# A change to a kernel

A Trainium2 kernel in raw Bass. Each change is traced through the code before it is run; then its result is given, and at the end why.

## The inputs

From the reference program:

~~~python
D_MODEL = 1024
BATCH = 1
SEQ = 1024
DEPTH = 2
DEC_BATCH = 8
DEC_SEQ = 4
PAST_LEN = 4096
PAGE_SIZE = 128
N_MIXERS = 2
N_ATTN_LAYERS = (DEPTH + 1) // 2
N_MLSTM_LAYERS = DEPTH // 2
N_META = 16
EPS = 1e-6
ATT_HEADS = 16
ATT_KV_HEADS = 4
ATT_GROUP = ATT_HEADS // ATT_KV_HEADS
ATT_HEAD_DIM = D_MODEL // ATT_HEADS
WINDOW = 128
ATT_BLOCK = 128
NUM_BUCKETS = 32
MAX_DISTANCE = 128
ML_HEADS = 4
ML_DK = (D_MODEL // 2) // ML_HEADS
ML_DV = D_MODEL // ML_HEADS
ML_CHUNK = 64
GATE_SOFTCAP = 15.0
D_FF = 4 * D_MODEL
kernel_name = "hybrid_swa_sink_mlstm_decoder_step"
~~~

The reference program's inputs, by name, type and shape:

~~~text
x_prompt: float32 [1, 1024, 1024]
x_sample: float32 [8, 4, 1024]
cache_k: float32 [1, 8, 128, 4, 64]
cache_v: float32 [1, 8, 128, 4, 64]
state_C: float32 [1, 8, 4, 128, 256]
state_n: float32 [1, 8, 4, 128]
state_m: float32 [1, 8, 4]
meta_tokens: float32 [16, 1024]
rel_table: float32 [32, 16]
norm_mix: float32 [2, 1024]
norm_mlp: float32 [2, 1024]
attn_w_qkv: float32 [1, 1024, 1536]
attn_q_norm: float32 [1, 64]
attn_k_norm: float32 [1, 64]
attn_sinks: float32 [1, 16]
attn_w_o: float32 [1, 1024, 1024]
mlstm_w_in: float32 [1, 1024, 3072]
mlstm_w_gate: float32 [1, 1024, 8]
mlstm_b_gate: float32 [1, 8]
mlstm_out_norm: float32 [1, 1024]
mlstm_w_out: float32 [1, 1024, 1024]
mlp_w_up: float32 [2, 1024, 4096]
mlp_w_down: float32 [2, 4096, 1024]
~~~

## The kernel

This version passes the check below. Parts that the changes do not touch are left out, as marked.

~~~python
from contextlib import ExitStack
import numpy as np
import concourse.bass as bass
from concourse import mybir
F32 = mybir.dt.float32
F32R = mybir.dt.float32r
ACT = mybir.ActivationFunctionType
ALU = mybir.AluOpType
AX = mybir.AxisListType.X
P = 128
D = 1024
KC = D // P
SEQ, META, NB, NS = 1024, 16, 8, 4
SAMPLE = NB * NS
BLK = 128
NBLK = SEQ // BLK
COL_S = SEQ
COL_M = SEQ + SAMPLE
T = SEQ + SAMPLE + META
TG = 358
TP = 3 * TG
TG1 = COL_M // 3
TILES = NBLK + 1
LAST = SAMPLE + META
EPS = 1e-6
QH, KH, HD, WIN = 16, 4, 64, 128
# ... lines 27 to 32 left out
BUCKETS, MAX_DISTANCE = 32, 128
LINE = 384
# ... lines 35 to 56 left out
def is_down(u):
    for u0 in (U_MLP0, U_MLP1):
        if u0 <= u < u0 + 8 * SLICES:
            return (u - u0) % 8 >= 4
    return False
def shape_constants():
# ... lines 63 to 71 left out
    js, ts = j % SAMPLE, t[:, :SAMPLE]
# ... lines 73 to 75 left out
def bucket_constant():
    out = np.zeros((BUCKETS + 1, LINE), np.float32)
    exact = BUCKETS // 2
    for e in range(LINE):
# ... lines 80 to 99 left out
def build(nc, a, out, scratch):
    with ExitStack() as ctx:
# ... lines 102 to 109 left out
        BUF = 4320
# ... lines 111 to 115 left out
        h_hi = at("h_hi", R1, [P, KC, TP], F32R)
        h_lo = at("h_lo", R2, [P, KC, TP], F32R)
# ... lines 118 to 123 left out
        hsq_hi = at("hsq_hi", R4, [P, TP], F32R)
        hsq_f = at("hsq_f", R4 + BUF, [P, TP])
        hsq_lo = at("hsq_lo", R4 + BUF, [P, TP], F32R)
# ... lines 127 to 133 left out
        v_tok = at("v_tok", R0 + 8608, [P, TILES, KH * HD])
        bias = at("bias", R0 + 8608 + 9216, [P, QH, 2 * BLK])
        v_meta = at("v_meta", R0 + 8608 + 9216 + 16384, [META, KH * HD])
# ... lines 137 to 142 left out
        sinks = at("sinks", at_c + 160, [P, QH])
        nsinks = at("nsinks", at_c + 224, [P, QH])
# ... lines 145 to 151 left out
        ps = ctx.enter_context(nc.psum_tensor("ps", [P, 8, 512], F32))
# ... lines 153 to 164 left out
        x_by_act, x_by_dve = sem("x_by_act"), sem("x_by_dve")
        raw_in = [sem("raw_in0"), sem("raw_in1")]
        w_hi_ready, w_lo_ready = sem("w_hi_ready"), sem("w_lo_ready")
        out_ready = sem("out_ready")
        out_free = sem("out_free")
# ... lines 170 to 173 left out
        head_sq, head_lo = sem("head_sq"), sem("head_lo")
        qk_sum, qk_ln, qk_rstd, qk_normed = sem("qk_sum"), sem("qk_ln"), sem("qk_rstd"), sem("qk_normed")
        vt_ready, v_taken = sem("vt_ready"), sem("v_taken")
        up_done, act_split, sq_done = sem("up_done"), sem("act_split"), sem("sq_done")
        line_out = sem("line_out")
        cache_t, cache_c, stored = sem("cache_t"), sem("cache_c"), sem("stored")
# ... lines 180 to 186 stand in the diff
            if down:
                return raw_k4[:, slot, :, 256 * j:256 * j + 256]
            return raw_k8[:, slot, :, 128 * j:128 * j + 128]
# ... lines 190 to 196 stand in the diff
                                 ACT.Copy).then_inc(w_hi_ready, 1)
        def split_lo(dve, slot, rslot, j, down, hi_wait):
            dve.wait_ge(w_hi_ready, hi_wait)
            nc.vector.tensor_tensor(unit_view(w_lo, slot, down), raw_unit(j, rslot, down),
# ... lines 201 to 208 stand in the diff
                split_lo(dve, u % 4, (u // 2) % 2, u % 2, is_down(u), u + 1)
        def out_banks(n):
            return 3 * (n % 2)
        def chunk_mms(slot, k, kc, cols, bank, hi, lo, k_of, start, stop, w=TG):
# ... lines 213 to 235 left out
        def pe_unit(pe, u, n, hi, lo, sides=None, first_norm=None, side_at=(2, 4, 6), w=TG):
            pe.wait_ge(w_lo_ready, u + 1)
            if n >= 2:
                pe.wait_ge(out_free, n - 1)
            for k in range(KC):
                if first_norm is not None:
                    pe.wait_ge(norm_lo, KC * first_norm + k + 1)
                if sides and k in side_at:
                    sides(side_at.index(k))
                last = chunk_mms(u % 4, k, 8, slice(0, P), out_banks(n), hi, lo, k, k == 0, k == KC - 1, w)
# ... lines 246 to 255 stand in the diff
        def norm_lo_dve(dve, m, f, x, h_hi, h_lo):
            dve.wait_ge(norm_hi, KC * m + f + 1)
            t = norm_cols(m)
            nc.vector.scalar_tensor_tensor(out=h_lo[:, f, t], in0=x[:, f, t], scalar=gains[:, gain_of[m], f:f + 1],
                                           in1=h_hi[:, f, t].bitcast(F32), op0=ALU.mult, op1=ALU.subtract
                                           ).then_inc(norm_lo, 1)
        def norm_acc_dve(dve, m, f):
            dve.wait_ge(norm_sq, KC * m + f + 1)
            if f >= 2:
                dve.wait_ge(norm_acc, (KC - 1) * m + f - 1)
            first = sq[0] if f == 1 else acc
            t = norm_cols(m)
            nc.vector.tensor_tensor(acc[:, t], first[:, t], sq[f % 2][:, t], ALU.add).then_inc(norm_acc, 1)
        def norm_pe(pe, m, g):
            pe.wait_ge(norm_acc, (KC - 1) * (m + 1))
            if g == 2:
                pe.wait_ge(norm_ln, 3 * m + 1)
            w = TG1 if m == 3 else TG
            nc.tensor.matmul(ps[:, 6 + g % 2, 0:w], ones, acc[:, g * w:g * w + w], start=True, stop=True
                             ).then_inc(norm_summed, 1)
# ... lines 276 to 283 left out
        def times_rstd(dst, n, scale=1.0, rows=slice(0, P), w=TG):
            r = rstd[rows, :, :] if w == TG else rstd1(rows)
            nc.vector.scalar_tensor_tensor(out=dst, in0=ps[rows, out_banks(n):out_banks(n) + 3, 0:w], scalar=scale,
                                           in1=r, op0=ALU.mult, op1=ALU.mult
                                           ).then_inc(out_free, 1)
        def x_rows(c):
            return BLK if c < NBLK else LAST
# ... lines 291 to 298 left out
        def load_x(sp):
            for c in range(TILES):
                if c < NBLK:
                    sp.dma_start(x_tok[:, c, :], a["x_prompt"][0, c * P:c * P + P, :]).then_inc(x_in[c], 16)
                else:
                    sp.dma_start(x_tok[0:SAMPLE, c, :], a["x_sample"].rearrange("b s d -> (b s) d")
                                 ).then_inc(x_in[c], 16)
                    sp.dma_start(x_tok[SAMPLE:LAST, c, :], a["meta_tokens"]).then_inc(x_in[c], 16)
        def x_tile_wait(eng, c):
            eng.wait_ge(x_in[c], 16 if c < NBLK else 32)
        def load_pe(pe):
            pe.wait_ge(ident_in, 16)
            for c in range(TILES):
                x_tile_wait(pe, c)
                n = x_rows(c)
                for half in range(2):
                    i = 2 * c + half
                    if i >= 8:
                        pe.wait_ge((x_by_act, x_by_dve)[half], (i - 8) // 2 + 1)
# ... lines 318 to 321 left out
                    last.then_inc(xt_ready, 1)
        def take_x(eng, c, half):
            n = x_rows(c)
# ... lines 325 to 331 stand in the diff
                dst = raw_k8[:, r % 2, :, :].rearrange("p k (c g d) -> p k c g d", c=2, g=2)
                for g in range(2):
                    for c in range(2):
                        c0 = gp * 512 + g * 256 + (i + c) * HD
# ... lines 336 to 342 stand in the diff
            for gp in range(2):
                for g in range(2):
                    sp.dma_start(raw_k8[HD * g:HD * g + HD, r % 2, 4 * gp:4 * gp + 4, :],
                                 w[gp, g][:, :, c0:c0 + 256]).then_inc(raw_in[r % 2], 16)
        def load_cols(sp, w, r, c0):
            sp.dma_start(raw_k8[:, r % 2, :, :],
                         w.rearrange("(k p) n -> p k n", p=P)[:, :, c0:c0 + 256]).then_inc(raw_in[r % 2], 16)
        V_UNITS, K_UNITS = 2, 2
        def qk_dst(u):
            c = u - V_UNITS
# ... lines 353 to 355 left out
        def qkv_side_pe(pe, u, g):
            s = 3 * u + g
            if s >= 2:
                t = s - 2
                pe.wait_ge(v_taken, t + 1) if t < 3 * V_UNITS else pe.wait_ge(qk_ln, t + 1 - 3 * V_UNITS)
            elif s == 0:
                pe.wait_ge(norm_ln, 3)
            if u >= V_UNITS:
                pe.wait_ge(head_lo, u - V_UNITS + 1)
                o = ps[:, side_bank(s), 0:TG]
                nc.tensor.matmul(o, head_ones_r[:, :], hsq_hi[:, g * TG:g * TG + TG], start=True, stop=False)
                nc.tensor.matmul(o, head_ones_r[:, :], hsq_lo[:, g * TG:g * TG + TG], start=False, stop=True
                                 ).then_inc(qk_sum, 1)
            else:
                pe.wait_ge(out_free, u + 1)
                src = vT[u]
                for t in range(4 * g, min(4 * g + 4, TILES)):
                    n = x_rows(t)
                    last = nc.tensor.transpose(ps[0:n, side_bank(s), (t % 4) * P:(t % 4) * P + P],
                                               src[:, t * P:t * P + n], ident)
                last.then_inc(vt_ready, 1)
        def qkv_pe(pe):
# ... lines 378 to 388 stand in the diff
                act.wait_ge(qk_sum, s + 1)
                if u > V_UNITS:
                    act.wait_ge(qk_normed, s - 2)
                nc.scalar.activation(head_rstd[:, g, :], ps[:, side_bank(3 * u + g), 0:TG], ACT.Ln,
                                     scale=1.0 / HD, bias=eps[:, 0:1]).then_inc(qk_ln, 1)
                act.wait_ge(qk_ln, s + 1)
                nc.scalar.activation(head_rstd[:, g, :], head_rstd[:, g, :], ACT.Exp, scale=-0.5
                                     ).then_inc(qk_rstd, 1)
        def qkv_act(act):
            for u in range(12):
                split_hi_static(act, u + AHEAD)
                if u == 0:
                    norm_rstd_act(act, 0)
                elif u > V_UNITS:
                    qkv_side_act(act, u - 1)
                if u == V_UNITS:
                    act.wait_ge(ident_in, 16)
                    nc.scalar.activation(head_ones_r[:, :], head_ones, ACT.Copy)
                    act.wait_ge(vt_ready, 3 * V_UNITS)
                if u >= V_UNITS:
                    act.wait_ge(out_free, u + 1)
                    if u > V_UNITS:
# ... lines 411 to 417 stand in the diff
                    gain = 1 if u < V_UNITS + K_UNITS else 0
                    dve.wait_ge(qk_rstd, 3 * (u - V_UNITS) + g + 1)
                    d = qk_dst(u)[:, g * TG:g * TG + TG]
                    nc.vector.scalar_tensor_tensor(out=d, in0=d, scalar=qk_gain[:, gain:gain + 1],
                                                   in1=head_rstd[:, g, :], op0=ALU.mult, op1=ALU.mult
                                                   ).then_inc(qk_normed, 1)
                else:
                    dve.wait_ge(vt_ready, 3 * u + g + 1)
                    if u == 0 and g == 0:
                        dve.wait_ge(x_saved, 16)
                        dve.wait_ge(norm_sq, KC)
                    n, tiles = (P, 4) if g < 2 else (LAST, 1)
                    nc.vector.tensor_copy(
# ... lines 431 to 449 stand in the diff
                for gp in range(2):
                    last = nc.tensor.transpose(ps[0:n, 4 + j, gp * P:gp * P + P], kn[:, gp, t * P:t * P + n], ident)
                last.then_inc(cache_t, 1)
        def caches_dve(dve):
            for j, (t, n) in enumerate(cache_src):
                dve.wait_ge(cache_t, j + 1)
                nc.vector.tensor_copy(tokout[j][0:n, :], ps[0:n, 4 + j, 0:256]).then_inc(cache_c, 1)
        def caches_v(sp):
# ... lines 458 to 460 left out
            sp.wait_ge(v_taken, 6)
            sp.dma_start(out[3][0, 0].rearrange("s h d -> s (h d)"), v_tok[:, NBLK - 1, :]).then_inc(kv_out, 16)
            for b in range(NB):
                sp.dma_start(out[5][0, b, WIN - NS:WIN].rearrange("s h d -> s (h d)"),
                               v_tok[NS * b:NS * b + NS, NBLK, :]).then_inc(kv_out, 16)
# ... lines 466 to 471 left out
        rel_ext = at("rel_ext", R4 + 2 * BUF, [BUCKETS + 1, QH])
        bucket = at("bucket", R4 + 2 * BUF + 64, [BUCKETS + 1, LINE])
        line = at("line", R0 + 35232, [QH, LINE])
        s_bias = at("s_bias", R1, [P, WIN + NS])
        line_in, line_mm, line_c = sem("line_in"), sem("line_mm"), sem("line_c")
        bias_in = sem("bias_in")
        rel_one = sem("rel_one")
        def bias_pool(pool):
            pool.dma_start(bucket[:, :], a["buckets"]).then_inc(line_in, 16)
            pool.dma_start(rel_ext[0:BUCKETS, :], a["rel_table"]).then_inc(line_in, 16)
        def line_src(base, dims):
            return bass.AP(scratch["line"].tensor, base, dims)
        def line_write(sp):
            sp.wait_ge(line_c, 1)
            sp.dma_start(scratch["line"][:, :, :], line[:, :].unsqueeze(1).to_broadcast([QH, BLK, LINE])
                         ).then_inc(line_out, 16)
        def bias_read(sp):
# ... lines 489 to 492 left out
            for s in range(4):
                gp, ip = divmod(s, 2)
                for par in range(2):
                    sp.dma_start(bias[:, 4 * s + 2 * par:4 * s + 2 * par + 2, :],
                                   line_src((8 * gp + 4 * par + 2 * ip) * BLK * LINE + BLK - 1,
                                            [[LINE - 1, P], [BLK * LINE, 2], [1, 2 * BLK]])
# ... lines 499 to 514 left out
        o_hi_done, o_taken, vmeta_done = sem("o_hi_done"), sem("o_taken"), sem("vmeta_done")
# ... lines 516 to 545 left out
        def att_transpose_pe(pe, n):
# ... lines 547 to 550 left out
            for k in range(4):
                bank = 4 + k // 2
                for part, (c0, nk) in enumerate(((k0, npk), (BLK, nq))):
                    if nk:
                        o = ps[0:nk, bank, (k % 2) * 2 * BLK + part * BLK:][:, 0:nq]
                        last = nc.tensor.transpose(o, prob[p_buf(n)][0:nq, k, c0:c0 + nk],
                                                   ident[0:nq, 0:nq])
            last.then_inc(t_done, 1)
        def att_values_pe(pe, n):
# ... lines 560 to 565 left out
            for i in range(2):
                for part, (t, nk) in enumerate(((pt, npk), (b - 1 if b else None, nq))):
                    for par in range(2):
                        cols = slice((2 * gp + par) * HD, (2 * gp + par) * HD + HD)
                        o = ps[HD * par:HD * par + HD, 6 + n % 2, BLK * i:BLK * i + nq]
                        v = v_tok[:, t, cols] if t is not None else v_meta[:, cols]
                        if nk:
                            last = nc.tensor.matmul(o, v, probT[0:nk, 2 * par + i, part, 0:nq],
                                                    start=part == 0 or npk == 0, stop=part == 1)
            last.then_inc(pv_done, 1)
        def att_pe(pe):
# ... lines 577 to 585 stand in the diff
                if n >= LAG:
                    att_transpose_pe(pe, n - LAG)
                if n == 1:
                    caches_pe(pe)
                if NG <= n < NG + 2:
                    turn_k_pe(pe, 2 * (n - NG))
                    turn_k_pe(pe, 2 * (n - NG) + 1)
                if n == NG + 2:
# ... lines 594 to 599 stand in the diff
            (qc, nq), (pc, _, npk), k0, k1, step = block_of(n)
            b3 = p_buf(n)
            st = stat[0:nq, b3, :, :]
# ... lines 603 to 605 left out
            elif n == 2:
                dve.wait_ge(qk_sum, 30)
# ... lines 608 to 664 left out
        def att_o_dve(dve, n):
# ... lines 666 to 669 left out
            nc.vector.tensor_tensor(lo, src, hi.bitcast(F32), ALU.subtract).then_inc(o_taken, 1)
        def att_act(act):
            for n in range(NG + LAG):
                if n >= LAG:
# ... lines 674 to 696 stand in the diff
                    att_o_dve(dve, n - LAG - 1)
            sample_softmax_dve(dve)
            sample_scale_dve(dve)
        SK = WIN + SAMPLE
# ... lines 701 to 704 left out
        pnT = at("pnT", R1 + 544 + 24576, [SAMPLE, 4, P])
# ... lines 706 to 711 left out
        small += [(s_sink[64 * half:64 * half + 64, 0:1],
                   bass.AP(a["attn_sinks"].tensor, 0, [[1, QH], [0, NS], [1, 1]])) for half in range(2)]
# ... lines 714 to 718 left out
        def sample_loads(sp):
# ... lines 720 to 723 left out
            for half in range(2):
                sp.dma_start(s_bias[64 * half:64 * half + 64, :],
                               line_src(BLK - 1, [[BLK * LINE, QH], [LINE - 1, NS], [1, WIN + NS]])
# ... lines 727 to 740 left out
        def turn_k_pe(pe, j):
# ... lines 742 to 744 left out
            elif j == 2:
# ... lines 746 to 771 left out
        def sample_scores_pe(pe):
# ... lines 773 to 775 left out
            for t in range(4):
                for c, ncol, keys in ((0, WIN, lambda gp, b: kcT[:, gp, b, :]),
                                      (WIN, SAMPLE, lambda gp, b: kn[:, gp, COL_S:COL_M])):
                    for gp in range(2):
                        for half in range(2):
                            b = 2 * t + half
                            c0 = 256 * (t % 2) + c
                            o = ps[64 * half:64 * half + 64, 2 + t // 2, c0:c0 + ncol]
# ... lines 784 to 811 left out
        def sample_turn_pe(pe):
# ... lines 813 to 815 left out
            for t in range(4):
                last = nc.tensor.transpose(ps[0:SAMPLE, 6, P * t:P * t + P], s_prob[:, t, WIN:SK], ident)
            last.then_inc(s_turns, 1)
        def sample_copy_dve(dve):
            dve.wait_ge(s_turns, 6)
            nc.vector.tensor_copy(pnT[:, :, :], ps[0:SAMPLE, 6, :].rearrange("p (t r) -> p t r", t=4)
# ... lines 822 to 826 left out
        def sample_values_pe(pe):
            pe.wait_ge(sp_copied, 2)
            own = pnT[:, :, :].rearrange("p t (h r) -> p t h r", h=2)
            for gp in range(2):
                cols = slice(P * gp, P * gp + P)
                nc.tensor.matmul(ps[:, 6, 256 * gp:256 * gp + 256], v_tok[0:SAMPLE, NBLK, cols],
# ... lines 833 to 849 left out
        def sample_o_dve(dve):
            for k in range(4):
                src, hi, lo = sample_o(k % 2, k // 2)
                dve.wait_ge(so_hi, 2 * (k // 2) + 2)
                nc.vector.tensor_tensor(lo, src, hi.bitcast(F32), ALU.subtract).then_inc(so_lo, 1)
        def add_x_dve(dve, n, f, x, m):
            dve.wait_ge(out_ready, n + 1)
            view, w = (grp1, TG1) if m == 3 else (grp, TG)
            nc.vector.tensor_tensor(view(x[:, f, :]), view(x[:, f, :]), ps[:, out_banks(n):out_banks(n) + 3, 0:w],
                                    ALU.add).then_inc(out_free, 1)
# ... lines 860 to 876 left out
        def wo_pe(pe):
# ... lines 878 to 889 left out
            for c in range(2, KC):
                pe_unit(pe, U_WO + c, N_WO + c, o_hi, o_lo)
        def project_act(act, u0, n0, m, x, h_hi):
            for c in range(KC):
                split_hi_static(act, u0 + c + AHEAD)
                act.wait_ge(out_free, n0 + c + 1)
                norm_act(act, m, c, x, h_hi)
        def project_dve(dve, u0, n0, m, x, h_hi, h_lo):
            for c in range(KC):
                split_lo_static(dve, u0 + c + AHEAD)
                if c >= 2:
                    norm_acc_dve(dve, m, c - 1)
                dve.wait_ge(x_back[c], 32)
                add_x_dve(dve, n0 + c, c, x, m)
            norm_acc_dve(dve, m, KC - 1)
            dve.wait_ge(out_ready, n0 + KC)
            for c in range(KC):
                norm_lo_dve(dve, m, c, x, h_hi, h_lo)
        def mlp_slice_sp(sp, layer, u0, i):
# ... lines 909 to 911 left out
            for j in range(4):
                slot = (r0 + j) % 2
                sp.wait_ge(w_lo_ready, i * 8 + (2 * (r0 + j) - 2))
                if j < 2:
                    src = up[:, :, bass.ds(i * 512 + 256 * j, 256)]
                    sp.dma_start(raw_k8[:, slot, :, :], src).then_inc(raw_in[slot], 16)
                else:
                    src = down[:, bass.ds(i * 4, 4), 512 * (j - 2):512 * (j - 2) + 512]
                    sp.dma_start(raw_k4[:, slot, :, :], src).then_inc(raw_in[slot], 16)
        def local_outs(j):
            return j + 1 if j < 4 else 2 * j - 2
        def mlp_raw_wait(u0, i, j):
            r = u0 // 2 + j // 2
            base = raw_target(u0 // 2 + (j // 2) % 2 - 2)
            return r % 2, i * 32 + (base + 16 * (j // 4 + 1))
        def mlp_split_hi(act, u0, n0, i, j):
            jj = j + AHEAD
            rslot, rwait = mlp_raw_wait(u0, i, jj)
            done = (n0 - 1, n0)[j] if j < 2 else n0 + local_outs(j - 2)
            split_hi(act, (u0 + jj) % 4, rslot, jj % 2, 4 <= jj < 8, rwait, i * 12 + done)
# ... lines 932 to 936 left out
        def mlp_slice_act(act, layer, u0, n0, i, prefetch=8, norm=None):
            ups = 4 * SLICES * layer
            t, _, _ = mlp_cols(layer)
            for j in range(8):
                if j < prefetch:
                    mlp_split_hi(act, u0, n0, i, j)
                if j < 4:
                    act.wait_ge(out_free, i * 12 + (n0 + j + 1))
                    nc.scalar.activation(act_hi[:, j, t], relu[j % 2][:, t], ACT.Square).then_inc(up_done, 1)
                elif norm:
                    for o in (2 * j - 8, 2 * j - 7):
                        act.wait_ge(out_free, i * 12 + (n0 + 5 + o))
                        if o == 0:
                            act.wait_ge(act_split, i * 4 + (ups + 4))
                        norm_act(act, norm[0], o, norm[1], norm[2])
        def mlp_slice_dve(dve, layer, u0, n0, i, x, prefetch=8, norm=None):
# ... lines 953 to 955 left out
            for j in range(8):
                if j < prefetch:
                    mlp_split_lo(dve, u0, i, j)
                if j < 4:
                    n = n0 + j
                    dve.wait_ge(out_ready, i * 12 + (n + 1))
                    nc.vector.scalar_tensor_tensor(out=view(relu[j % 2][:, :]),
                                                   in0=ps[:, out_banks(n):out_banks(n) + 3, 0:w], scalar=0.0,
                                                   in1=r, op0=ALU.max, op1=ALU.mult
                                                   ).then_inc(out_free, 1)
                    dve.wait_ge(out_free, i * 12 + (n + 1))
# ... lines 967 to 972 left out
                    nc.vector.tensor_tensor(act_lo[:, j, t], relu_sq[:, t], act_hi[:, j, t].bitcast(F32),
                                            ALU.subtract).then_inc(act_split, 1)
                else:
                    for o in (2 * j - 8, 2 * j - 7):
                        n = n0 + 4 + o
                        dve.wait_ge(out_ready, i * 12 + (n + 1))
                        dve.wait_ge(out_free, i * 12 + (n0 + o - 7))
                        nc.vector.tensor_tensor(view(x[:, o, :]), view(x[:, o, :]),
                                                ps[:, out_banks(n):out_banks(n) + 3, 0:w], ALU.add
                                                ).then_inc(out_free, 1)
                        if norm and o:
                            if o >= 2:
                                norm_acc_dve(dve, norm[0], o - 1)
                            norm_lo_dve(dve, norm[0], o - 1, *norm[1:])
            if norm:
                norm_acc_dve(dve, norm[0], KC - 1)
                norm_lo_dve(dve, norm[0], KC - 1, *norm[1:])
        def mlp_slice_pe(pe, layer, u0, n0, i, h_hi, h_lo):
            ups = 4 * SLICES * layer
            _, w, _ = mlp_cols(layer)
            for j in range(8):
                pe.wait_ge(w_lo_ready, i * 8 + (u0 + j + 1))
                slot = (u0 + j) % 4
                deep, hi, lo = (8, h_hi, h_lo) if j < 4 else (4, act_hi, act_lo)
                for c in range(1 if j < 4 else 2):
                    o = j if j < 4 else 4 + 2 * (j - 4) + c
                    pe.wait_ge(out_free, i * 12 + (n0 + o - 1))
# ... lines 1000 to 1015 left out
        u_s = at("u_s", R0 + 8 * ROWB, [MH, SAMPLE])
# ... lines 1017 to 1036 left out
        sw_s = at("sw_s", R4 + 4096, [P, SAMPLE])
# ... lines 1038 to 1042 left out
        qz = at("qz", R2 + 10240, [P, MH, NB, SAMPLE])
        y_s = at("y_s", R2 + 14336, [P, DV])
        y_gs = at("y_gs", R2 + 15360, [P, KC, SAMPLE])
# ... lines 1046 to 1056 left out
        dec_s = at("dec_s", at_c + 352 + 512, [P, SAMPLE])
        w_s = at("w_s", at_c + 352 + 640, [P, MH, SAMPLE])
# ... lines 1059 to 1092 left out
        def gates_pool(pool):
            pool.wait_ge(out_free, N_IN)
# ... lines 1095 to 1102 left out
        def gates_pe(pe):
            n = N_IN
            pe.wait_ge(wg_split, 1)
            pe.wait_ge(out_free, n - 1)
# ... lines 1107 to 1117 left out
        def gates_act1(act):
            act.wait_ge(gate_dve, 1)
            act.wait_ge(out_free, N_IN + 1)
# ... lines 1121 to 1128 left out
        def gates_dve(dve):
# ... lines 1130 to 1135 left out
            nc.vector.tensor_tensor(grp(t_f[:, :]), ps[64:64 + MH, out_banks(N_IN):out_banks(N_IN) + 3, 0:TG],
                                    rstd[64:64 + MH, :, :], ALU.mult).then_inc(out_free, 1)
# ... lines 1138 to 1197 left out
        def s_loads(sp):
# ... lines 1199 to 1204 left out
            sp.dma_start(dec_s[:, :], line_src(COL_S, [[TP, MH], [0, SAMPLE], [1, SAMPLE]])).then_inc(s_in, 16)
# ... lines 1206 to 1235 left out
        def in_side_pe(pe, vc, g):
# ... lines 1237 to 1243 left out
            pe.wait_ge(out_free, N_IN + 1 + 8 + vc + 1)
# ... lines 1245 to 1253 left out
        def s_prep_pe(pe):
            pe.wait_ge(out_free, N_IN + 1 + 8)
# ... lines 1256 to 1271 left out
        def s_prep_dve(dve):
# ... lines 1273 to 1276 left out
            nc.vector.tensor_tensor(sw_s[:, :], ps[:, 7, P:P + SAMPLE], dec_s[:, :], ALU.mult).then_inc(s_prep, 1)
# ... lines 1278 to 1287 left out
        def in_side_dve(dve, vc):
            if vc == 0:
                dve.wait_ge(gate_act, 4)
                dve.wait_ge(stored, 16 * 2)
                nc.vector.memset(v[SAMPLE:64, NBLK, :, :], 0.0).then_inc(v_ones, 1)
# ... lines 1293 to 1305 left out
        def in_act(act):
            for c in range(24):
# ... lines 1308 to 1318 left out
                if c >= 16:
                    act.wait_ge(out_free, N_IN + c + 2)
# ... lines 1321 to 1378 left out
        def hview(bank, n, rows=P):
# ... lines 1380 to 1407 left out
        def outputs_pe(pe, c):
            pe.wait_ge(qs_ready, c)
            if c == 1:
                pe.wait_ge(out_free, N_OUT)
# ... lines 1412 to 1424 left out
        def states_pe(pe, c):
            pe.wait_ge(kts_ready, c + 1)
            rows, t = (slice(SAMPLE, LAST), NBLK) if c == 0 else (slice(0, P), c - 1)
            if c == 0:
                pe.wait_ge(out_free, N_OUT - 1)
# ... lines 1430 to 1440 left out
        def chunks_pe(pe):
            keys_pe(pe, 1)
            for c in range(1, TILES):
                outputs_pe(pe, c)
                if c < NBLK:
                    scores_pe(pe, c + 1)
                states_pe(pe, c)
                if c < NBLK:
# ... lines 1449 to 1494 left out
        def keys_dve(dve, c):
# ... lines 1496 to 1499 left out
            else:
                dve.wait_ge(wk0_ready, 1)
                rows, wk = slice(SAMPLE, LAST), wk0[SAMPLE:LAST, :].unsqueeze(2)
# ... lines 1503 to 1539 left out
        def y_lo_dve(dve, c):
            cs = slice(BLK * (c - 1), BLK * c)
            dve.wait_ge(yhi_ready, c)
            nc.vector.tensor_tensor(y_lo[:, :, cs], y_g[:, :, :], y_hi[:, :, cs].bitcast(F32), ALU.subtract
                                    ).then_inc(ylo_ready, 1)
        def chunks_dve(dve):
# ... lines 1546 to 1548 left out
            for c in range(1, TILES):
                root_dve(dve, c)
                states_dve(dve, c, (0, 1))
                if c < NBLK:
# ... lines 1553 to 1557 left out
                if c < NBLK:
# ... lines 1559 to 1566 left out
        def wk0_act(act):
            act.wait_ge(cols_ready, 1)
            act.wait_ge(mlast_in, 16)
            for h in range(MH):
                last = nc.scalar.activation(wk0[SAMPLE:LAST, h:h + 1], mlast[SAMPLE:LAST, h:h + 1], ACT.Exp,
                                            bias=colv[SAMPLE:LAST, NBLK, h:h + 1])
# ... lines 1573 to 1603 left out
        def chunks_act(act):
            decay_act(act, 2)
            for c in range(1, TILES):
# ... lines 1607 to 1611 left out
                if c == NBLK:
# ... lines 1613 to 1628 left out
        def s_num_pe(pe):
            pe.wait_ge(sw_ready, NBLK)
# ... lines 1631 to 1665 left out
        def s_gate_dve(dve):
# ... lines 1667 to 1674 left out
            nc.vector.tensor_tensor(y_lo[:, :, SC], y_gs[:, :, :], y_hi[:, :, SC].bitcast(F32), ALU.subtract
# ... lines 1676 to 1717 left out
        def x2_load(sp):
            sp.wait_ge(ylo_ready, NBLK)
# ... lines 1720 to 1735 left out
        def out_pe(pe):
# ... lines 1737 to 1741 left out
            pe.wait_ge(y_ready, NBLK)
            first_out_pe(pe, 0)
            pe.wait_ge(ylo_ready, NBLK)
            pe.wait_ge(s_lo, 1)
            first_out_pe(pe, 2).then_inc(out_ready, 1)
            for c in range(1, KC):
# ... lines 1748 to 1753 left out
                pe_unit(pe, U_OUT + c, N_OUT + c, y_hi, y_lo, sides, side_at=at_k, w=TG1)
        def out_dve(dve):
            for c in range(KC):
                split_lo_static(dve, U_OUT + c + AHEAD)
# ... lines 1758 to 1762 left out
                for f in NORM3_AT[c]:
                    if f:
                        norm_acc_dve(dve, 3, f)
                dve.wait_ge(x2_in[c], 48)
                add_x_dve(dve, N_OUT + c, c, x2, 3)
            norm_acc_dve(dve, 3, KC - 1)
# ... lines 1769 to 1772 left out
        def out_act(act):
            for c in range(KC + 1):
                if c < KC:
                    split_hi_static(act, U_OUT + c + AHEAD)
                for f in NORM3_AT[c]:
                    act.wait_ge(out_free, N_OUT + f + 1)
# ... lines 1779 to 1784 left out
                    norm_act(act, 3, f, x2, h_hi2)
        y_st = at("y_st", R0, [P, TILES, D])
        y_t, y_act, y_dve, y_out = sem("y_t"), sem("y_by_act"), sem("y_by_dve"), sem("y_out")
        def y_pe(pe):
            pe.wait_ge(out_free, N_MLP1 + 12 * SLICES)
# ... lines 1790 to 1803 left out
        def y_store(sp):
            for i in range(2 * TILES):
# ... lines 1806 to 1808 left out
                if t < NBLK:
                    sp.dma_start(out[0][0, t * P:t * P + P, cols], y_st[:, t, cols]).then_inc(y_out, 16)
                else:
                    sp.dma_start(out[1].rearrange("b s d -> (b s) d")[:, cols], y_st[0:SAMPLE, t, cols]
# ... lines 1813 to 1818 left out
        @block.sync
        def _(sp):
            load_x(sp)
# ... lines 1822 to 1828 stand in the diff
                    sp.dma_start(scratch["x0"], x[:, :, :]).then_inc(x_saved, 16)
                if r == 2:
                    line_write(sp)
# ... lines 1832 to 1864 left out
            y_store(sp)
        @block.gpsimd
# ... lines 1867 to 1872 stand in the diff
                    sample_bias_pool(pool)
            gates_pool(pool)
# ... lines 1875 to 1882 left out
        def _(act):
# ... lines 1884 to 1888 left out
            for dst, src in small:
                act.dma_start(dst, src, allow_slow_non_contiguous=True).then_inc(const_in, 16)
# ... lines 1891 to 1903 stand in the diff
            sample_copy_act(act)
            sample_o_act(act)
            project_act(act, U_WO, N_WO, 1, x, h_hi)
# ... lines 1907 to 1913 left out
            mlp_slice_act(act, 0, U_MLP0, N_MLP0, SLICES - 1, norm=(2, x, h_hi))
# ... lines 1915 to 1926 left out
                nc.scalar.activation(o, src, ACT.Copy).then_inc(y_act, 1)
        @block.vector
# ... lines 1929 to 1936 stand in the diff
            dve.wait_ge(gains_t, 1)
            nc.vector.tensor_copy(gains[:, :, :].rearrange("p m k -> p (m k)"), ps[:, 7, 0:5 * KC]
                                  ).then_inc(gains_ready, 1)
# ... lines 1940 to 1951 stand in the diff
            nc.vector.tensor_scalar(qk_gain[:, 0:1], qk_gain[:, 0:1], HD ** -0.5, None, ALU.mult)
            nc.vector.tensor_scalar(bg15[:, :], bgate[:, :], 1.0 / CAP, None, ALU.mult)
# ... lines 1954 to 1957 left out
            project_dve(dve, U_WO, N_WO, 1, x, h_hi, h_lo)
# ... lines 1959 to 1961 left out
            for dst, src in wg_cols:
                last = nc.vector.tensor_tensor(wg_lo[:, :, dst], wg_raw[:, :, src], wg_hi[:, :, dst].bitcast(F32),
                                               ALU.subtract)
# ... lines 1965 to 1968 left out
            mlp_slice_dve(dve, 0, U_MLP0, N_MLP0, SLICES - 1, x, norm=(2, x, h_hi, h_lo))
# ... lines 1970 to 1977 left out
            dve.wait_ge(n_out, 32)
            for i in range(1, 2 * TILES, 2):
                o, src = y_take(dve, i)
# ... lines 1981 to 1996 stand in the diff
            for g in range(3):
                norm_pe(pe, 1, g)
            with pe.Fori(0, SLICES) as i:
                mlp_slice_pe(pe, 0, U_MLP0, N_MLP0, i, h_hi, h_lo)
# ... lines 2001 to 2004 left out
            for g in range(3):
                norm_pe(pe, 3, g)
# ... lines 2007 to 2017 left out
_SCRATCH = {"x0": [P, KC, TP], "x1": [P, KC, TP], "og": [P, KC, TP], "line": [QH, BLK, LINE]}
# ... lines 2019 to 2038 left out
~~~

## The check

Each version is built for the chip and then run in the instruction-level simulator with its race detector on. The run must end, and the outputs must be finite and agree with the reference within bounds. A version can fail by a data race, a semaphore race, a deadlock, NaN or inf, wrong values, a read of memory that it has not written, or a refusal by the build. The simulator fills memory that was never written with NaN and refuses most reads of bytes that still belong to an earlier tile. The race detector takes semaphore waits and drains, with what follows from them, as order. Queue order serves between TensorE's matmuls and transposes, except in the row-tile case below; on another engine it does not order a compute instruction's write after an earlier compute instruction's read, whatever the distance. It also counts as data races, when nothing orders them, two engines on one PSUM bank and 32-partition quadrant, reads included; two matmuls from different row tiles of one tiling mode into one bank and quadrant; and two Pool instructions in which different Q7 cores both read or both write the same 16 partitions, the cores being counted from each operand's start partition. A wait on an engine's compute instruction covers its earlier compute instructions. Most reads of SBUF or PSUM bytes last written under another tensor's name are refused, padding included.

## Change 1, to the kernel above

~~~diff
--- before.py
+++ after.py
@@ -180,7 +180,7 @@
         kv_out = sem("kv_out")
         raw_k8 = raw[:, :, :].rearrange("p s (k n) -> p s k n", k=8)
         raw_k4 = raw[:, :, :].rearrange("p s (k n) -> p s k n", k=4)
-        raw_per = [16] * 2 + [64] * 4 + [64] * 4 + [16] * 200
+        raw_per = [0, 16] + [64] * 4 + [64] * 4 + [16] * 200
         def raw_target(r):
             return sum(raw_per[r % 2:r + 1:2])
         def raw_unit(j, slot, down):
@@ -190,7 +190,8 @@
         def unit_view(w, slot, down):
             return w[:, slot, :].rearrange("p (k n) -> p k n", k=4 if down else 8)
         def split_hi(act, slot, rslot, j, down, raw_wait, outs_wait):
-            act.wait_ge(raw_in[rslot], raw_wait)
+            if raw_wait is not None:
+                act.wait_ge(raw_in[rslot], raw_wait)
             if outs_wait is not None:
                 act.wait_ge(out_ready, outs_wait)
             nc.scalar.activation(unit_view(w_hi, slot, down), raw_unit(j, rslot, down),
@@ -201,8 +202,10 @@
                                     unit_view(w_hi, slot, down).bitcast(F32), ALU.subtract
                                     ).then_inc(w_lo_ready, 1)
         def split_hi_static(act, u):
+            if u < 2:
+                act.wait_ge(line_in, 48)
             if u < U_END:
-                split_hi(act, u % 4, (u // 2) % 2, u % 2, is_down(u), raw_target(u // 2),
+                split_hi(act, u % 4, (u // 2) % 2, u % 2, is_down(u), raw_target(u // 2) if u >= 2 else None,
                          outs_through(u - 4) if u >= 4 else None)
         def split_lo_static(dve, u):
             if u < U_END:
@@ -246,10 +249,15 @@
             last.then_inc(out_ready, 1)
         def norm_cols(m):
             return slice(0, COL_M if m == 3 else TP)
-        def norm_act(act, m, f, x, h_hi):
+        def norm_hi_act(act, m, f, x, h_hi):
             t = norm_cols(m)
             nc.scalar.activation(h_hi[:, f, t], x[:, f, t], ACT.Copy,
                                  scale=gains[:, gain_of[m], f:f + 1]).then_inc(norm_hi, 1)
+        def norm_act(act, m, f, x, h_hi):
+            norm_hi_act(act, m, f, x, h_hi)
+            norm_sq_act(act, m, f, x)
+        def norm_sq_act(act, m, f, x):
+            t = norm_cols(m)
             if f >= 2:
                 act.wait_ge(norm_acc, (KC - 1) * m + f - 1)
             nc.scalar.activation(sq[f % 2][:, t], x[:, f, t], ACT.Square).then_inc(norm_sq, 1)
@@ -325,7 +333,7 @@
             eng.wait_ge(xt_ready, 2 * c + half + 1)
             src = ps[:, (2 * c + half) % 8, :].rearrange("p (f n) -> p f n", f=4)[:, :, 0:n]
             return x[:, 4 * half:4 * half + 4, c * P:c * P + n], src
-        def load_qkv(sp, r):
+        def load_qkv(sp, r, landed=None):
             w = a["attn_w_qkv"][0].rearrange("(k p) n -> p k n", p=P)
             if r >= 2:
                 gp, i = (r - 2) // 2, 2 * (r % 2)
@@ -336,7 +344,7 @@
                         sp.dma_start(dst[:, :, c, g, :], w[:, :, c0:c0 + HD]).then_inc(raw_in[r % 2], 16)
             else:
                 c0 = 256 * (5 - r)
-                sp.dma_start(raw_k8[:, r % 2, :, :], w[:, :, c0:c0 + 256]).then_inc(raw_in[r % 2], 16)
+                sp.dma_start(raw_k8[:, r % 2, :, :], w[:, :, c0:c0 + 256]).then_inc(landed or raw_in[r % 2], 16)
         def load_wo(sp, r):
             w = a["attn_w_o"][0].rearrange("(gp g i d) n -> gp g d i n", gp=2, g=2, i=4)
             c0 = 256 * (r - U_WO // 2)
@@ -378,11 +386,13 @@
             for u in range(12):
                 if u == 0:
                     pe_unit(pe, u, u, h_hi, h_lo, first_norm=0)
-                    for g in range(3):
-                        norm_pe(pe, 0, g)
+                    pe.wait_ge(line_c, 1)
+                elif u == 1:
+                    pe_unit(pe, u, u, h_hi, h_lo, lambda g: norm_pe(pe, 0, g), side_at=(5, 6, 7))
+                elif u == 2:
+                    pe_unit(pe, u, u, h_hi, h_lo, lambda i: qkv_side_pe(pe, i // 3, i % 3), side_at=(1, 2, 3, 5, 6, 7))
                 else:
-                    pe_unit(pe, u, u, h_hi, h_lo, lambda g, u=u: qkv_side_pe(pe, u - 1, g),
-                            side_at=(2, 4, 6) if u == 2 else (5, 6, 7) if u == 1 else (4, 5, 6))
+                    pe_unit(pe, u, u, h_hi, h_lo, lambda g, u=u: qkv_side_pe(pe, u - 1, g), side_at=(4, 5, 6))
         def qkv_side_act(act, u):
             for g in range(3):
                 s = 3 * (u - V_UNITS) + g
@@ -411,7 +421,6 @@
                         act.wait_ge(qk_sum, 3 * (u - V_UNITS))
                     nc.scalar.activation(hsq_f[:, :], qk_dst(u), ACT.Square)
                     nc.scalar.activation(hsq_hi[:, :], qk_dst(u), ACT.Square).then_inc(head_sq, 1)
-            qkv_side_act(act, 11)
         def qkv_side_dve(dve, u):
             for g in range(3):
                 if u >= V_UNITS:
@@ -431,19 +440,26 @@
                         v_tok[0:n, 4 * g:4 * g + tiles, u * P:(u + 1) * P],
                         ps[0:n, side_bank(3 * u + g), :].rearrange("p (t n) -> p t n", t=4)[:, 0:tiles, :]
                     ).then_inc(v_taken, 1)
+        def hsq_lo_dve(dve, u):
+            dve.wait_ge(head_sq, u - V_UNITS + 1)
+            nc.vector.tensor_tensor(hsq_lo[:, :], hsq_f[:, :], hsq_hi[:, :].bitcast(F32), ALU.subtract
+                                    ).then_inc(head_lo, 1)
         def qkv_dve(dve):
             for u in range(12):
                 split_lo_static(dve, u + AHEAD)
-                if u:
+                if u == 2:
+                    qkv_side_dve(dve, 0)
+                if u >= 2:
                     qkv_side_dve(dve, u - 1)
                 dve.wait_ge(out_ready, u + 1)
                 if u == 0:
                     dve.wait_ge(norm_rstd, 1)
                 times_rstd(grp(qk_dst(u) if u >= V_UNITS else vT[u][:, :]), u)
-                if u >= V_UNITS:
-                    dve.wait_ge(head_sq, u - V_UNITS + 1)
-                    nc.vector.tensor_tensor(hsq_lo[:, :], hsq_f[:, :], hsq_hi[:, :].bitcast(F32), ALU.subtract
-                                            ).then_inc(head_lo, 1)
+                if V_UNITS <= u < 11:
+                    hsq_lo_dve(dve, u)
+                if u == V_UNITS + 1:
+                    dve.wait_ge(v_taken, 6)
+                    nc.vector.tensor_copy(v_meta[:, :], v_tok[SAMPLE:LAST, NBLK, :]).then_inc(vmeta_done, 1)
         cache_src = [(NBLK - 1, BLK), (NBLK, SAMPLE)]
         def caches_pe(pe):
             for j, (t, n) in enumerate(cache_src):
@@ -577,9 +593,6 @@
             pe.wait_ge(vmeta_done, 1)
             pe.wait_ge(v_taken, 6)
             for n in range(NG + LAG):
-                if n == 2:
-                    for g in range(3):
-                        qkv_side_pe(pe, 11, g)
                 if n == LAG:
                     pe.wait_ge(qk_ln, 30)
                     pe.wait_ge(cache_c, 2)
@@ -594,6 +607,9 @@
                     sample_scores_pe(pe)
                 if n < NG:
                     att_scores_pe(pe, n)
+                if n == 2:
+                    for g in range(3):
+                        qkv_side_pe(pe, 11, g)
                 if n >= LAG:
                     att_values_pe(pe, n - LAG)
         def att_softmax_dve(dve, n):
@@ -674,23 +690,24 @@
                     att_pT_act(act, n - LAG)
                 if 1 <= n <= NG:
                     att_exp_act(act, n - 1)
+                if n == 2:
+                    qkv_side_act(act, 11)
                 if NG <= n < NG + 2:
                     turn_k_act(act, 2 * (n - NG) + 1)
         def att_dve(dve):
-            dve.wait_ge(v_taken, 6)
-            nc.vector.tensor_copy(v_meta[:, :], v_tok[SAMPLE:LAST, NBLK, :]).then_inc(vmeta_done, 1)
             dve.wait_ge(bias_in, 16 * 8)
             for n in range(NG + LAG + 1):
                 if n == 2:
-                    qkv_side_dve(dve, 11)
+                    hsq_lo_dve(dve, 11)
+                    caches_dve(dve)
                 if n == SPREAD_AT:
                     spread_dve(dve)
                 if n < NG:
                     att_softmax_dve(dve, n)
-                if n == 2:
-                    caches_dve(dve)
                 if 1 <= n <= NG:
                     att_den_dve(dve, n - 1)
+                if n == 2:
+                    qkv_side_dve(dve, 11)
                 if NG <= n < NG + 2:
                     turn_k_dve(dve, 2 * (n - NG))
                 if n > LAG:
@@ -1822,7 +1839,8 @@
             for r in range(U_MLP0 // 2):
                 if r >= 2:
                     sp.wait_ge(w_lo_ready, 2 * r - 2)
-                load_qkv(sp, r) if r < 6 else load_wo(sp, r)
+                if r:
+                    load_qkv(sp, r) if r < 6 else load_wo(sp, r)
                 if r == 1:
                     sp.wait_ge(x_by_act, TILES)
                     sp.wait_ge(x_by_dve, TILES)
@@ -1867,6 +1885,7 @@
         def _(pool):
             nc.gpsimd.memset(rel_ext[BUCKETS:BUCKETS + 1, :], 1.0).then_inc(rel_one, 1)
             bias_pool(pool)
+            load_qkv(pool, 0, line_in)
             for n in range(NG):
                 att_scale_pool(pool, n)
                 if n == BUILD_AT:
@@ -1891,13 +1910,15 @@
             for c in range(TILES):
                 o, i = take_x(act, c, 0)
                 nc.scalar.activation(o, i, ACT.Copy).then_inc(x_by_act, 1)
+            split_hi_static(act, 0)
             act.wait_ge(x_by_act, TILES)
             act.wait_ge(x_by_dve, TILES)
             act.wait_ge(gains_ready, 1)
             for f in range(KC):
-                norm_act(act, 0, f, x, h_hi)
-                if f in (1, 2):
-                    split_hi_static(act, f - 1)
+                norm_hi_act(act, 0, f, x, h_hi)
+            split_hi_static(act, 1)
+            for f in range(KC):
+                norm_sq_act(act, 0, f, x)
             qkv_act(act)
             att_act(act)
             sample_exp_act(act)
@@ -1929,8 +1950,6 @@
         def _(dve):
             nc.vector.memset(eps[:, :], EPS)
             nc.vector.memset(x[:, :, T:TP], 0.0)
-            dve.wait_ge(line_mm, 1)
-            nc.vector.tensor_copy(line[:, :], ps[0:QH, 0, 0:LINE]).then_inc(line_c, 1)
             for c in range(TILES):
                 o, i = take_x(dve, c, 1)
                 nc.vector.tensor_copy(o, i).then_inc(x_by_dve, 1)
@@ -1940,12 +1959,14 @@
             dve.wait_ge(gains_ready, 1)
             dve.wait_ge(x_by_dve, TILES)
             dve.wait_ge(x_by_act, TILES)
+            split_lo_static(dve, 0)
             for f in range(KC):
                 norm_lo_dve(dve, 0, f, x, h_hi, h_lo)
-                if f:
-                    norm_acc_dve(dve, 0, f)
-                if f in (1, 2):
-                    split_lo_static(dve, f - 1)
+            split_lo_static(dve, 1)
+            dve.wait_ge(line_mm, 1)
+            nc.vector.tensor_copy(line[:, :], ps[0:QH, 6, 0:LINE]).then_inc(line_c, 1)
+            for f in range(1, KC):
+                norm_acc_dve(dve, 0, f)
             dve.wait_ge(const_in, 16 * len(small))
             nc.vector.tensor_scalar(nsinks[:, :], sinks[:, :], -1.0, None, ALU.mult)
             nc.vector.tensor_scalar(s_sink[:, 1:2], s_sink[:, 0:1], -1.0, None, ALU.mult)
@@ -1981,16 +2002,16 @@
                 nc.vector.tensor_copy(o, src).then_inc(y_dve, 1)
         @block.tensor
         def _(pe):
-            pe.wait_ge(line_in, 32)
-            pe.wait_ge(rel_one, 1)
-            nc.tensor.matmul(ps[0:QH, 0, 0:LINE], rel_ext[:, :], bucket[:, :], start=True, stop=True
-                             ).then_inc(line_mm, 1)
-            pe.wait_ge(line_c, 1)
             load_pe(pe)
             pe.wait_ge(gains_in, 48)
             pe.wait_ge(x_by_dve, 8)
             nc.tensor.transpose(ps[:, 7, 0:5 * KC], gain_rows[:, :], ident[0:5 * KC, 0:5 * KC]
                                 ).then_inc(gains_t, 1)
+            pe.wait_ge(line_in, 48)
+            pe.wait_ge(rel_one, 1)
+            pe.wait_ge(x_by_act, 8)
+            nc.tensor.matmul(ps[0:QH, 6, 0:LINE], rel_ext[:, :], bucket[:, :], start=True, stop=True
+                             ).then_inc(line_mm, 1)
             qkv_pe(pe)
             att_pe(pe)
             wo_pe(pe)
~~~

### Trace

1. The diff in order.
- `raw_per` starts `[0, 16]`, so every `raw_target` of even r drops by 16.
- `split_hi` may skip `raw_in`; `split_hi_static` waits `line_in` 48 for u < 2.
- `norm_act` splits into `norm_hi_act` and `norm_sq_act`.
- `load_qkv` gains `landed`.
- `qkv_pe`: norm sums move into unit 1 and both v sides into unit 2; a `line_c` wait follows unit 0.
- `qkv_act` drops `qkv_side_act(11)`. `qkv_dve` delays side 0 to u = 2, drops `hsq_lo` of unit 11 and adds the `v_meta` copy at u = 3.
- Attention: side 11 and `caches_dve` are reordered on PE, ACT and DVE at n = 2.
- SP skips r = 0; Pool loads it on `line_in`.
- ACT and DVE openings are reordered. The line matmul moves from bank 0 at the start to bank 6 after the gains transpose.

2. Raw counts. Is every `raw_in[0]` wait still met exactly? r = 0 now increments `line_in`, and `raw_target(0)` is 0 and unused. r = 2 gives 0+64 = 64, and the four-part load with 16 each supplies 64. r = 1 keeps 16. `mlp_raw_wait` takes its base from `raw_target`, so it shifts by the same 16. The sums agree.

3. `line_in`. Three Pool DMAs add 16 each, total 48, and both printed waits ask for 48. The Trainium skill's DMA page says that only the full count means that all the data has landed when DMAs share a semaphore; 48 is the full count. Raw slot 0 is next written by r = 2 on SP after `w_lo_ready` 2, which follows both readers of units 0 and 1. The load has 1024 runs of 1 KiB, a plain f32 copy, legal on Pool.

4. Opening on ACT and DVE. ACT: takes, split_hi(0), eight norm_hi, split_hi(1), eight norm_sq. DVE: takes, split_lo(0) on `w_hi_ready` 1, norm_lo f on `norm_hi` f+1, split_lo(1) on 2, `line_mm`, then norm_acc 1..7. norm_sq 2 waits `norm_acc` 1, whose instruction waits `norm_sq` 2. norm_sq 7 waits 6, whose instruction waits `norm_sq` 7, counting f = 0..6. No circle. split_hi(0) now precedes the `x_by_dve` wait; the place of `w_hi` against `x_tok` is left out.

5. Line matmul. Bank 6 held i = 6 and i = 14, the latter c = 7, half 0, taken by ACT; `pe.wait_ge(x_by_act, 8)` covers it. i = 16 and 17 are banks 0 and 1. DVE reads bank 6 and sets `line_c`, and PE waits it before unit 1, whose side at k = 5 writes bank 6 next. Bank 7 held the gains, read by DVE before norm_lo, which unit 0 waits. Operands `rel_ext` and `bucket` sit at R4 + 2*BUF for longer now. Could `sq` or `acc` overlie them? `acc` is written after DVE's `line_mm` wait. `sq` is written by ACT with only `line_in` behind it, and its address is not printed. hsq_hi and hsq_f take the first two BUF slots, but nothing printed puts `sq` in the third.

6. Units 0 to 2. Unit 0 needs `w_lo_ready` 1 and norm_lo 1..8. Unit 1 needs `w_lo_ready` 2; at k = 5, `norm_acc` 7; at k = 7, `norm_ln` 1 from ACT, which at u = 0 first does split_hi(2) on `raw_in[1]` 16, needing nothing from PE. DVE u = 0 then frees `out_free` 1, and u = 1 frees 2. Unit 2 asks `out_free` 1, then sides i = 0..5 at k = 1, 2, 3, 5, 6, 7. s = 0 waits `norm_ln` 3; s = 2..5 wait `v_taken` 1..4; side 1 waits `out_free` 2, which comes from DVE u = 1. DVE at u = 2 does split_lo(4), fed by split_hi(4) on `out_ready` 1 and `raw_in[0]` 64, then takes sides 0 and 1. ACT at u = 2 waits `vt_ready` 6, given inside unit 2, then `out_free` 3. No circle.

7. Does vT[1], now written before the `x_saved` wait, hit x? v_tok at R0+8608 overlies x, hence that wait. ACT waits `vt_ready` 6 before writing hsq, which suggests vT shares the hsq slots rather than R0. The address itself is left out. v_tok and the R0 writes still follow `x_saved` and `norm_sq` 8, and norm_hi precedes norm_sq on ACT, so all x reads are covered.

8. `v_meta` at u = 3: `v_taken` 6 is waited, so v_tok is complete. v_meta spans R0+34208 to 35232, above bias and below line at 35232. x's tail up to 34368 is dead after `x_saved` and `norm_sq` 8. `vmeta_done` is incremented once.

9. SP: after r = 2, line_write waits `line_c`, set by DVE before norm_acc, which needs only a line matmul that no SP work after r = 2 feeds. r = 3 waits `w_lo_ready` 4, from DVE u = 1. Free of a circle.

10. Attention at n = 2. PE's side 11 now stands after `if n == LAG: pe.wait_ge(qk_ln, 30)`. If LAG were 2 this would hang, since qk_ln 28..30 need side 11. LAG's value is left out, but the earlier order bounds it: PE at n == LAG also waits `cache_c` 2 before scores(2), while DVE ran caches after softmax(2), which reads those scores. With LAG 2 that would already hang, and with LAG 1 `qk_ln` 30 would precede side 11. The passing version thus needs LAG of at least 3.

11. The chain with LAG at least 3: PE scores(2), side 11 on `head_lo` 10, from DVE's hsq_lo(11) first at n = 2. g = 2 waits `qk_ln` 28, from ACT after exp(1), which needs DVE softmax(1) at n = 1. DVE softmax(2) waits `qk_sum` 30, met by PE. ACT waits `qk_normed` 25..27, from side 10 at u = 11. DVE side 11 waits `qk_rstd` 28..30, behind den(1). At n = 3 PE's `qk_ln` 30 is met. It runs.

12. Memory in that window. hsq_f and hsq_lo share R4+BUF, so whatever spared hsq_lo until n = 2 spares hsq_f. softmax(2) still has its `qk_sum` 30 wait before overwriting hsq. Two things rest on unseen addresses: head_rstd is now read after softmax(2), and tokout is written before the `qk_sum` 30 wait. Bank 6 and 7 value writes begin at n = LAG, after `qk_ln` 30. Cache copies from banks 4 and 5 still follow `cache_t`. The waits in scores(2) are left out; unit 11's q was not ready for scores(0) and (1) before either.

13. Weighing. Counts, banks and cross-engine chains close in the printed lines. The riskiest new access is the bank 6 line matmul, closed by `pe.wait_ge(x_by_act, 8)` and by `pe.wait_ge(line_c, 1)`. The remaining danger is a data race through an alias of `sq`, head_rstd or tokout, which no printed line shows. The forecast is a pass, with a race as the likeliest alternative.

Verdict before the run: it passes the check (chance of passing: 69 in 100).

### Result

The version failed with a data race.

~~~text
PsumBankConflict: PSUM bank conflict (core 0): DVE READ(ps) and the earlier PE WRITE(ps) both use PSUM bank 3, partitions 0-31, and nothing orders them: the earlier instruction is PE instruction #1028 and engine DVE is only synchronized with PE instructions through #1013.
Prior Instruction I-5377 :  PE Matmult out=[dt.float32@ps_set+1904:[[4096, 128], [1, 16]]] in=[dt.float32@kn_70_set+138528:[[2148, 64], [1, 16]], dt.float32@q_69_set+550962:[[8592, 64], [1, 128]]] start_tensor_calc=True stop_tensor_calc=True tile_size=(64, 128) tile_position=(64, 0) 
Current Instruction I-2345 : DVE TensorScalarPtr wait:S[out_ready]>=12 out=[dt.float32@q_69_set+7518:[[8592, 128], [1, 1074]]] in=[dt.float32@ps_set+1536:[[4096, 128], [512, 3], [1, 358]], 1, dt.float32@rstd_65_set:[[1074, 128], [1, 1074]]] op0=AluOpType.mult reverse0=False op1=AluOpType.mult reverse1=False apply_transpose=False is_tensor_scalar_addr=False is_scalar_tensor_tensor=True is_tensor_tensor_scan=False negate_second_output=False  update:S[out_free]++1
~~~

## Trying a fix

The message pairs the DVE read by `times_rstd` of unit 11 (`out_ready` 12, banks 3 to 5) with PE #1028. That write starts at 1904 = 3*512 + 368, in bank 3: a score matmul of `kn` columns from 1056 and `q` slot 1, likely n = 1. DVE knows PE only through #1013, likely unit 11's last matmul. `att_pe` begins with waits on `vmeta_done` 1 and `v_taken` 6. `vmeta_done` used to be raised in `att_dve`, after all of `qkv_dve`, so it also freed banks 3 to 5. The change raises it at u == V_UNITS + 1, eight units early. `caches_pe` at n == 1 writes banks 4 and 5 and lost the same order. PE needs the release of unit 11, `out_free` 12, before both. One wait beside `vmeta_done` supplies it and keeps the early copy.

~~~diff
--- before.py
+++ after.py
@@ -593,4 +593,5 @@
             pe.wait_ge(vmeta_done, 1)
             pe.wait_ge(v_taken, 6)
+            pe.wait_ge(out_free, 12)
             for n in range(NG + LAG):
                 if n == LAG:
~~~

`out_free` rises once per unit, so 12 is unit 11's read. It also covers the normalising of units up to 10 that DVE did earlier. Unit 10's banks were already closed by `head_lo` 9 inside unit 11. DVE needs only `out_ready` 12 and `qk_rstd` 27 to get there, both given before `att_pe`, so no circle forms. What remains is a hidden second race through an address left out, such as `head_rstd` or `tokout`; a pass is likelier. Chance of passing: 73 in 100.

The patched version failed with a data race.

~~~text
RaceCondition: Single-core race (core 0)
READ(head_ones_r_85) without proper synchronization with prior op WRITE(tokout1_84) which is DVE instruction #124, but this READ is only synchronized with DVE instructions through #122.
Prior Instruction I-2370 : DVE TensorCopy wait:S[cache_t]>=2 out=[dt.float32@tokout1_84_set:[[256, 32], [1, 256]]] in=[dt.float32@ps_set+2560:[[4096, 32], [1, 256]]]  update:S[cache_c]++1
Current Instruction I-5387 :  PE Matmult wait:S[head_lo]>=10 out=[dt.float32@ps_set+3584:[[4096, 128], [1, 358]]] in=[dt.float32r@hsq_hi_60_set:[[1074, 128], [1, 358]], dt.float32r@head_ones_r_85_set:[[128, 128], [1, 128]]] start_tensor_calc=True stop_tensor_calc=False tile_size=(128, 128) tile_position=(0, 0) 
~~~

### A second try, on top of the first

The bank 3 conflict is gone, and a second fault that it hid now shows. The message pairs PE I-5387, the first matmul of `qkv_side_pe(pe, 11, g)` on `head_lo` 10, which reads `head_ones_r`, with DVE #124, the second copy of `caches_dve`, which writes `tokout1`. The two tensors overlap, so without an order the copy can also spoil the ones that side 11 still reads. The change put `caches_dve` straight behind `hsq_lo_dve(dve, 11)`, which only gives `head_lo` 10. Before, it followed side 11 on DVE and the `qk_sum` 30 wait of softmax(2). The copies must follow side 11's matmuls. Behind `qkv_side_dve(dve, 11)` they also come after its `head_rstd` reads, though only in DVE's queue order, which the check would not take to cover a possible alias of `tokout0`.

~~~diff
--- before.py
+++ after.py
@@ -701,5 +701,4 @@
                 if n == 2:
                     hsq_lo_dve(dve, 11)
-                    caches_dve(dve)
                 if n == SPREAD_AT:
                     spread_dve(dve)
@@ -710,4 +709,5 @@
                 if n == 2:
                     qkv_side_dve(dve, 11)
+                    caches_dve(dve)
                 if NG <= n < NG + 2:
                     turn_k_dve(dve, 2 * (n - NG))
~~~

DVE now reaches the copies after `qk_sum` 30 and `qk_rstd` 30, so every read of `head_ones_r` is past. PE asks `cache_c` 2 only at n == LAG, at least 3, and DVE at n = 2 needs PE only through `caches_pe`, scores(2) and side 11, so no circle forms. `cache_c` 2 covers `qk_normed` 30 again. The remaining risk is softmax(2) overwriting `head_rstd` through an address left out, since side 11 still runs after it; a pass is likelier. Chance of passing: 77 in 100.

The patched version passed the check.

The run confirms both repairs in the simulator; the patched version was not run on a chip. It cures both faults. The wait on `out_free` 12 stands before n = 0 and so gives up any overlap of group 0 with unit 11's read that its banks, which are left out, would have allowed; the copies lose the earlier place that the change gave them. The `tokout0` alias is a guess at left-out lines. "DVE needs only `out_ready` 12 and `qk_rstd` 27" is false: `split_lo` also waits `w_hi_ready`. Nor are both given before `att_pe`: ACT raises `qk_rstd` 27, and PE waits only for `qk_ln` 25 in unit 11. What that step needs from PE, `qk_sum` 27, is raised in unit 11, so no circle forms all the same.

## Why change 1 failed

The first fault is decided by one bank and quadrant on two engines, from the check and the Trainium skill's PSUM page. That page measured TensorE writes against VectorE reads raising `PSUM_COLLISION` even at disjoint columns, so an overlap harms a chip too. Before the change, `pe.wait_ge(vmeta_done, 1)` protected these banks, since DVE raised it after all of `qkv_dve`.

The second fault is a write that has to come after a read of shared SBUF bytes; in the run it came first, with no order between the two. DVE may write them once a wait shows that PE's last read is done, here `qk_sum` 30, raised by the matmul that ends side 11. Before the change, DVE met that order before it reached the copies.

The trace in hindsight. Step 8 stopped short, though its sentences hold. It checked what the moved copy reads and that "`vmeta_done` is incremented once", but not what `pe.wait_ge(vmeta_done, 1)` had carried from its old place. Step 11 then ran "PE scores(2), side 11" without asking who frees banks 3 to 5 for the first scores and for `caches_pe`. `out_banks(11)` = 3 and PE's last projection wait, `out_free` 10 in unit 11, would have shown the gap before the run. Step 12's remark about q's readiness closes nothing for the banks, and step 13's claim that banks close was false. So was its claim that the remaining danger was only an alias, since the first race was over a bank.

Step 12 did note that tokout is written before the `qk_sum` 30 wait, and step 13 named tokout as a possible alias. The second message bears that out, with `head_ones_r` as the tensor that shares bytes with `tokout1`. The patched version has the copies behind side 11. The LAG bound in step 10 and the counts in steps 2, 6 and 11 hold.

To carry over. When an increment moves earlier on its engine, list every wait on it and every earlier instruction it used to cover. Then recheck each PSUM bank that the waiting engine writes next, here the last projection unit's banks. When a write moves ahead of a wait, recheck which tensors share its bytes and who still reads them.
